# A change to a kernel

A Trainium2 kernel in Tile for eight cores. Each change is traced through the code before it is run; then its result is given, and at the end why.

## The reference

~~~python
import math
import jax, jax.numpy as jnp
from jax import lax
import numpy as np
D_MODEL = 1024
BATCH = 1
SEQ = 512
DEPTH = 1
MIX_WIDTH = D_MODEL
ATTN_WIDTH = D_MODEL // 2
CONV_WIDTH = MIX_WIDTH - ATTN_WIDTH
HEAD_DIM = 64
N_HEADS = ATTN_WIDTH // HEAD_DIM
ROT_DIM = HEAD_DIM // 4
ROPE_THETA = 500000.0
MOBA_BLOCK = 256
MOBA_TOP_K = 3
Q_CHUNK = 64
CONV_WIDTH_K = 31
D_FF = 4 * D_MODEL
EPS = 1e-6
IN_COLS = 3 * ATTN_WIDTH + 2 * CONV_WIDTH
kernel_name = "hybrid_moba_conformer_parallel_heads"
def rms_norm(x, g):
    xf = x.astype(jnp.float32)
    y = xf * lax.rsqrt(jnp.mean(xf * xf, axis=-1, keepdims=True) + EPS)
    return (y * g.astype(jnp.float32)).astype(x.dtype)
def layer_norm(x, g, b):
    xf = x.astype(jnp.float32)
    mu = jnp.mean(xf, axis=-1, keepdims=True)
    var = jnp.mean(jnp.square(xf - mu), axis=-1, keepdims=True)
    y = (xf - mu) * lax.rsqrt(var + EPS)
    return (y * g.astype(jnp.float32) + b.astype(jnp.float32)).astype(x.dtype)
def rope_tables(seq, dtype):
    half = ROT_DIM // 2
    inv_freq = ROPE_THETA ** (-jnp.arange(half, dtype=jnp.float32) * 2.0 / ROT_DIM)
    ang = jnp.arange(seq, dtype=jnp.float32)[:, None] * inv_freq[None, :]
    return jnp.cos(ang).astype(dtype), jnp.sin(ang).astype(dtype)
def partial_rope(x, cos, sin):
    half = ROT_DIM // 2
    x1 = x[..., :half]
    x2 = x[..., half:ROT_DIM]
    rot = jnp.concatenate([x1 * cos - x2 * sin, x2 * cos + x1 * sin], axis=-1)
    return jnp.concatenate([rot, x[..., ROT_DIM:]], axis=-1)
def moba_attention(q, k, v):
    B, H, S, Dh = q.shape
    s_pad = -(-S // MOBA_BLOCK) * MOBA_BLOCK
    padw = ((0, 0), (0, 0), (0, s_pad - S), (0, 0))
    q = jnp.pad(q, padw)
    k = jnp.pad(k, padw)
    v = jnp.pad(v, padw)
    nb = s_pad // MOBA_BLOCK
    k_blk = k.reshape(B, H, nb, MOBA_BLOCK, Dh)
    v_blk = v.reshape(B, H, nb, MOBA_BLOCK, Dh)
    k_mean = jnp.mean(k_blk.astype(jnp.float32), axis=3)
    gate = jnp.einsum('bhsd,bhnd->bhsn', q.astype(jnp.float32), k_mean)
    q_blk = jnp.arange(s_pad) // MOBA_BLOCK
    past = jnp.arange(nb)[None, :] < q_blk[:, None]
    gate = jnp.where(past[None, None], gate, -jnp.inf)
    n_sel = min(MOBA_TOP_K, max(nb - 1, 1))
    _, sel_idx = lax.top_k(gate, n_sel)
    sel_ok = sel_idx < q_blk[None, None, :, None]
    n_chunks = s_pad // Q_CHUNK
    q_c = jnp.moveaxis(q.reshape(B, H, n_chunks, Q_CHUNK, Dh), 2, 0)
    idx_c = jnp.moveaxis(sel_idx.reshape(B, H, n_chunks, Q_CHUNK, n_sel), 2, 0)
    ok_c = jnp.moveaxis(sel_ok.reshape(B, H, n_chunks, Q_CHUNK, n_sel), 2, 0)
    gather = jax.vmap(jax.vmap(lambda blocks, ix: blocks[ix]))
    scale = HEAD_DIM ** -0.5
    def step(args):
        c, qb, ix, ok = args
        start = c * Q_CHUNK
        own = start // MOBA_BLOCK
        k_own = lax.dynamic_index_in_dim(k_blk, own, axis=2, keepdims=False)
        v_own = lax.dynamic_index_in_dim(v_blk, own, axis=2, keepdims=False)
        qpos = start + jnp.arange(Q_CHUNK)
        kpos = own * MOBA_BLOCK + jnp.arange(MOBA_BLOCK)
        own_logits = jnp.einsum('bhqd,bhkd->bhqk', qb, k_own).astype(jnp.float32) * scale
        own_logits = jnp.where((kpos[None, :] <= qpos[:, None])[None, None], own_logits, -jnp.inf)
        k_sel = gather(k_blk, ix)
        v_sel = gather(v_blk, ix)
        sel_logits = jnp.einsum('bhqd,bhqjtd->bhqjt', qb, k_sel).astype(jnp.float32) * scale
        sel_logits = jnp.where(ok[..., None], sel_logits, -jnp.inf)
        sel_logits = sel_logits.reshape(B, H, Q_CHUNK, n_sel * MOBA_BLOCK)
        probs = jax.nn.softmax(jnp.concatenate([sel_logits, own_logits], axis=-1), axis=-1)
        probs = probs.astype(v.dtype)
        p_sel = probs[..., :n_sel * MOBA_BLOCK].reshape(B, H, Q_CHUNK, n_sel, MOBA_BLOCK)
        p_own = probs[..., n_sel * MOBA_BLOCK:]
        return (jnp.einsum('bhqjt,bhqjtd->bhqd', p_sel, v_sel)
                + jnp.einsum('bhqk,bhkd->bhqd', p_own, v_own))
    out = lax.map(step, (jnp.arange(n_chunks), q_c, idx_c, ok_c))
    out = jnp.moveaxis(out, 0, 2).reshape(B, H, s_pad, Dh)
    return out[:, :, :S]
def conformer_conv(u, b_glu, w_dw, b_dw, g_ln, b_ln):
    u = u + b_glu
    a, gte = jnp.split(u, 2, axis=-1)
    h = a * jax.nn.sigmoid(gte)
    h = lax.conv_general_dilated(h, w_dw, window_strides=(1,),
                                 padding=[(CONV_WIDTH_K - 1, 0)],
                                 dimension_numbers=('NWC', 'WIO', 'NWC'),
                                 feature_group_count=CONV_WIDTH) + b_dw
    h = layer_norm(h, g_ln, b_ln)
    return jax.nn.swish(h)
def setup_float32(seed: int = 0) -> dict:
    key = jax.random.key(0)
    ks = jax.random.split(key, 16)
    f32 = jnp.float32
    L = DEPTH
    nrm = lambda k, shape, fan: jax.random.normal(k, shape, f32) * fan ** -0.5
    return {
        "x": jax.random.normal(ks[0], (BATCH, SEQ, D_MODEL), f32),
        "g_mix_norm": 1.0 + 0.02 * jax.random.normal(ks[1], (L, D_MODEL), f32),
        "w_in": nrm(ks[2], (L, D_MODEL, IN_COLS), D_MODEL),
        "b_glu": 0.02 * jax.random.normal(ks[3], (L, 2 * CONV_WIDTH), f32),
        "w_dw": nrm(ks[4], (L, CONV_WIDTH_K, 1, CONV_WIDTH), CONV_WIDTH_K),
        "b_dw": 0.02 * jax.random.normal(ks[5], (L, CONV_WIDTH), f32),
        "g_conv_ln": 1.0 + 0.02 * jax.random.normal(ks[6], (L, CONV_WIDTH), f32),
        "b_conv_ln": 0.02 * jax.random.normal(ks[7], (L, CONV_WIDTH), f32),
        "w_out": nrm(ks[8], (L, MIX_WIDTH, D_MODEL), MIX_WIDTH),
        "g_mlp_norm": 1.0 + 0.02 * jax.random.normal(ks[9], (L, D_MODEL), f32),
        "w_mlp_in": nrm(ks[10], (L, D_MODEL, D_FF), D_MODEL),
        "w_mlp_out": nrm(ks[11], (L, D_FF, D_MODEL), D_FF),
        "g_final": 1.0 + 0.02 * jax.random.normal(ks[12], (D_MODEL,), f32),
    }
def reference_float32(x, g_mix_norm, w_in, b_glu, w_dw, b_dw, g_conv_ln, b_conv_ln,
              w_out, g_mlp_norm, w_mlp_in, w_mlp_out, g_final):
    B, S, _ = x.shape
    cos, sin = rope_tables(S, x.dtype)
    h = x
    for l in range(DEPTH):
        xn = rms_norm(h, g_mix_norm[l])
        proj = xn @ w_in[l]
        q, k, v, u = jnp.split(proj, [ATTN_WIDTH, 2 * ATTN_WIDTH, 3 * ATTN_WIDTH], axis=-1)
        to_heads = lambda t: t.reshape(B, S, N_HEADS, HEAD_DIM).transpose(0, 2, 1, 3)
        q = partial_rope(to_heads(q), cos, sin)
        k = partial_rope(to_heads(k), cos, sin)
        attn = moba_attention(q, k, to_heads(v))
        attn = attn.transpose(0, 2, 1, 3).reshape(B, S, ATTN_WIDTH)
        conv = conformer_conv(u, b_glu[l], w_dw[l], b_dw[l], g_conv_ln[l], b_conv_ln[l])
        mixed = jnp.concatenate([attn, conv], axis=-1)
        h = h + mixed @ w_out[l]
        hn = rms_norm(h, g_mlp_norm[l])
        ff = jnp.square(jax.nn.relu(hn @ w_mlp_in[l]))
        h = h + ff @ w_mlp_out[l]
    return rms_norm(h, g_final)
_drawn_inputs = setup_float32
def setup_float32(seed=0):
    import zlib
    import numpy as np
    out = dict(_drawn_inputs(seed))
    spreads = {}
    factors = {'g_mix_norm': 5.251,
     'b_glu': 17.136,
     'b_dw': 13.095,
     'g_conv_ln': 58.118,
     'b_conv_ln': 22.66,
     'g_mlp_norm': 10.697,
     'g_final': 23.416}
    for name, (base, spread) in spreads.items():
        noise = np.random.default_rng([zlib.crc32(name.encode()), seed]).standard_normal(out[name].shape)
        drawn = base * np.exp(spread * noise) if base else spread * noise
        out[name] = __import__('jax').numpy.asarray(drawn.astype(out[name].dtype))
    for name, factor in factors.items():
        out[name] = (out[name] * factor).astype(out[name].dtype)
    return out
def setup_inputs():
    return {k: jnp.asarray(v).astype(jnp.bfloat16) for k, v in setup_float32(0).items()}
def reference(**inputs):
    out = reference_float32(**{k: v.astype(jnp.float32) for k, v in inputs.items()})
    return jax.tree.map(lambda v: v.astype(jnp.bfloat16), out)
~~~

## The kernel

This version passes the check below. Lines that stand in the diff are not repeated here, as marked.

~~~python
import numpy as np
import ml_dtypes
from concourse import mybir, bass
BF = mybir.dt.bfloat16
F32 = mybir.dt.float32
AF = mybir.ActivationFunctionType
OP = mybir.AluOpType
AX = mybir.AxisListType
G = [list(range(8))]
EPS = 1e-6
# ... lines 11 to 16 stand in the diff
        "b_dw": (None, ALL),
    }
def _consts():
# ... lines 20 to 29 stand in the diff
            for b in range(2):
                k = 30 - 2 * m - b + q
# ... lines 32 to 122 stand in the diff
        for h in range(2):
# ... lines 124 to 178 stand in the diff
                    T.matmul(cp[:, 0:128], lhsT=wd[:, m, :, :].rearrange("p b c -> p (b c)"), rhs=hT[:, s0:s0 + 128],
                             start=(m == 0), stop=(m == 15))
# ... lines 181 to 281 stand in the diff
                    T.matmul(hp[:, 64 * o:64 * o + 64], lhsT=wo[k][:, 128 * o:128 * o + 128], rhs=cm[:, k, :],
                             start=False, stop=False, skip_group_check=True)
            for hf in range(2):
                for o in range(4 * hf, 4 * hf + 4):
                    for k in range(4):
                        T.matmul(hp[:, 64 * o:64 * o + 64], lhsT=wo[4 + k][:, 128 * o:128 * o + 128], rhs=ra[:, k, :],
                                 start=False, stop=(k == 3), skip_group_check=True)
            hpv = hp[:].rearrange("p (o t) -> p o t", o=8)
            hs = [st([128, 4, 64], BF, f"hs{i}") for i in range(2)]
            for hf in range(2):
                V.tensor_tensor(hs[hf][:], hpv[:, 4 * hf:4 * hf + 4, :],
                                gmlp[:, 4 * hf:4 * hf + 4].unsqueeze(2).to_broadcast([128, 4, 64]), OP.mult)
                inc = cc.remote_dma_broadcast_einops(hg[hf][:], hs[hf][:], remote_sem=sems[2 + hf], repeat="R p k t -> S p R k t")
                cc.wait_inc(sems[2 + hf], inc, acquire=[hg[hf][:]])
# ... lines 296 to 306 stand in the diff
            hq = st([128, 128], F32, "hq")
# ... lines 308 to 360 stand in the diff
~~~

## The check

Each version is built for the chip and then run in the instruction-level simulator with its race detector on. The run must end, and the outputs must be finite and agree with the reference within bounds. A version can fail by a data race, a semaphore race, a deadlock, NaN or inf, wrong values, a read of memory that it has not written, or a refusal by the build. The simulator fills memory that was never written with NaN and refuses most reads of bytes that still belong to an earlier tile. Tile gives a tile its slot at its first write; tiles of one tag take their slots in the order in which the code first writes them, while other ready work may be reordered; a deadlock over slots is found when the kernel is built.

## Change 1, to the kernel above

~~~diff
--- before.py
+++ after.py
@@ -11,6 +11,7 @@
 ALL = ("core_a", "core_b", "hbm")
 def input_shard_spec():
     return {
+        "x": (None, ALL, None),
         "w_mlp_in": (None, None, ALL),
         "w_mlp_out": (None, ALL, None),
         "w_dw": (None, None, None, ALL),
@@ -20,10 +21,9 @@
     bf = ml_dtypes.bfloat16
     p = np.arange(128)
     ident = np.eye(128, dtype=np.float32)
+    psel = (p[:, None] % 64 == p[None, :] % 64).astype(np.float32)
+    c0 = np.concatenate([ident, psel], axis=1)
     mask = np.where(p[None, :] <= p[:, None], 0.0, -1e30)
-    sel_e = (p[:, None] == 2 * np.arange(64)[None, :]).astype(np.float32)
-    sel_o = (p[:, None] == 2 * np.arange(64)[None, :] + 1).astype(np.float32)
-    d64 = (p[:, None] % 64 == np.arange(64)[None, :]).astype(np.float32)
     taps = np.zeros((2, 128, 33), np.float32)
     for q in range(2):
         for m in range(16):
@@ -32,91 +32,82 @@
                 if 0 <= k <= 30:
                     taps[q, k, m * 2 + b] = 0.5
         taps[q, 31, 32] = 1.0
+    perm = np.zeros((128, 128), np.float32)
+    for base in (0, 64):
+        for m in range(16):
+            perm[base + (m + 8) % 16, base + m] = 1.0
     win = np.zeros((128, 240), np.float32)
     win[p, 112 + p % 16] = 1.0
-    ssel = (p[:, None] % 16 == p[None, :] % 16).astype(np.float32) / 1024.0
-    gsel = np.zeros((128, 128), np.float32)
-    for cg in range(8):
-        gsel[24 + cg, cg * 16:(cg + 1) * 16] = 1.0
-    bsel = np.zeros((128, 128), np.float32)
-    bsel[32, :] = 1.0
-    one = np.full((128, 128), 1.0 / 512.0, np.float32)
-    c1 = np.concatenate([mask, sel_e, sel_o, d64, taps[0], taps[1], win, ssel, gsel, bsel, one], axis=1)
-    half = 8
-    inv = 500000.0 ** (-np.arange(half, dtype=np.float32) * 2.0 / 16)
+    c1 = np.concatenate([taps[0], taps[1], perm, mask, win], axis=1)
+    inv = 500000.0 ** (-np.arange(8, dtype=np.float32) * 2.0 / 16)
     ang = np.arange(512, dtype=np.float32)[:, None] * inv[None, :].astype(np.float32)
-    cos, sin = np.cos(ang), np.sin(ang)
-    tab = np.concatenate([cos, cos, -sin, sin], axis=1).astype(np.float32)
-    tab = tab.reshape(4, 128, 32).transpose(1, 0, 2).reshape(128, 128)
-    return ident.astype(bf), np.ascontiguousarray(c1).astype(bf), np.ascontiguousarray(tab)
+    cos, sin = np.cos(ang).T, np.sin(ang).T
+    tab = np.stack([np.concatenate([cos, cos]), np.concatenate([-sin, sin])], axis=1)
+    return c0.astype(bf), np.ascontiguousarray(c1).astype(bf), np.ascontiguousarray(tab.reshape(16, 1024)).astype(np.float32)
 def kernel(tc, ins, outs):
     nc = tc.nc
     V, A, T, P, SP = nc.vector, nc.scalar, nc.tensor, nc.gpsimd, nc.sync
-    ident_np, c1_np, tab_np = _consts()
-    d_ident = nc.inline_tensor(ident_np, name="c_ident")
+    c0_np, c1_np, tab_np = _consts()
+    d_c0 = nc.inline_tensor(c0_np, name="c_zero")
     d_c1 = nc.inline_tensor(c1_np, name="c_one")
     d_tab = nc.inline_tensor(tab_np, name="c_tab")
     NC1 = c1_np.shape[1]
     pid = nc.sync.partition_id()
     x = ins["x"]
     out = outs[0]
-    with tc.sbuf_pool(name="sb", bufs=1) as sb, tc.psum_pool(name="pp", bufs=8) as pp:
+    with tc.sbuf_pool(name="sb", bufs=1) as sb, tc.psum_pool(name="pp", bufs=8) as pp, tc.manual_schedule():
         def st(shape, dt, name):
             return sb.tile(shape, dt, name=name, tag=name)
         def ps(name):
             return pp.tile([128, 512], F32, name=name, tag="ps")
         def psb(name):
             return pp.tile([128, 1024], BF, name=name, tag="ps")
+        rx = [st([128, 8, 4, 64], BF, f"rx{i}") for i in range(2)]
         rc = st([128, 4, 64], BF, "rc")
         ra = st([128, 4, 64], BF, "ra")
         hg = [st([128, 8, 4, 64], BF, f"hg{i}") for i in range(2)]
         rp = [st([128, 1024], BF, f"rp{i}") for i in range(4)]
         fo = [st([128, 1024], BF, f"fo{i}") for i in range(4)]
-        ident = st([128, 128], BF, "ident")
+        c0 = st([128, 256], BF, "c0")
         c1 = st([128, NC1], BF, "c1")
-        tab = st([128, 4, 32], F32, "tab")
-        xt = [st([128, 1024], BF, f"x{j}") for j in range(4)]
+        tab = st([128, 2, 512], F32, "tab")
+        xo = st([128, 512], BF, "xo")
         win = st([128, 8, 320], BF, "win")
-        vec = st([128, 128], BF, "vec")
+        vA = st([128, 128], BF, "vA")
+        vB = st([128, 128], BF, "vB")
+        gfin = st([128, 128], BF, "gfin")
         wt = st([128, 192], BF, "wt")
-        xo = st([128, 1024], BF, "xo")
         wo = [st([128, 1024], BF, f"wo{k}") for k in range(8)]
         w1 = [st([128, 4, 512], BF, f"w1{h}") for h in range(2)]
         w2 = [st([128, 1024], BF, f"w2{k}") for k in range(4)]
-        P.memset(vec[:], 0.0)
-        P.memset(wt[:], 0.0)
-        P.memset(xo[:], 0.0)
-        dummy = st([128, 1], F32, "dummy")
-        V.memset(dummy[:], 0.0)
-        nhalf = st([128, 64], F32, "nhalf")
-        P.memset(nhalf[:], -0.5)
-        epst = st([128, 1], F32, "epst")
-        V.memset(epst[:], EPS)
-        A.activation(dummy[:], dummy[:], AF.Exp)
-        A.dma_start(out=ident[:], in_=d_ident[:, :])
-        SP.dma_start(out=xt[0][:], in_=x[0, 0:128, :])
+        LNEXP = "natural_log_exp_and_others"
+        for h in range(2):
+            SP.dma_start(out=xo[64 * h:64 * h + 64, :], in_=x[0, :, 512 * h:512 * h + 512])
+        A.dma_start(out=c0[:], in_=d_c0[:, :])
+        V.memset(vA[:], 0.0)
+        V.memset(vB[:], 0.0)
+        V.memset(wt[:], 0.0)
+        A.dma_start(out=vA[0:8, :], in_=ins["g_mix_norm"][0].rearrange("(k p) -> k p", p=128))
+        A.preload_act_table_set(LNEXP)
         wv = ins["w_in"][0].rearrange("(k p) (g c) -> p k g c", p=128, c=512)
-        for h in range(2):
-            for g in range(5):
-                sg = (2, 1, 0, 3, 4)[g]
-                SP.dma_start(out=win[:, 4 * h:4 * h + 4, g * 64:(g + 1) * 64],
-                             in_=wv[:, 4 * h:4 * h + 4, sg, bass.ds(pid * 64, 64)])
-            SP.dma_start(out=xt[1 + h][:], in_=x[0, 128 * (1 + h):128 * (2 + h), :])
-        SP.dma_start(out=xt[3][:], in_=x[0, 384:512, :])
-        A.dma_start(out=vec[0:8, :], in_=ins["g_mix_norm"][0].rearrange("(k p) -> k p", p=128))
-        A.dma_start(out=c1[:], in_=d_c1[:, :])
-        A.dma_start(out=tab[:], in_=d_tab[:, :].rearrange("p (j c) -> p j c", j=4))
-        A.dma_start(out=vec[8:16, :], in_=ins["g_mlp_norm"][0].rearrange("(k p) -> k p", p=128))
-        A.dma_start(out=vec[16:20, :].rearrange("a (r b) -> a r b", r=8),
-                    in_=ins["g_conv_ln"][0].rearrange("(r a b) -> a r b", a=4, b=16))
-        A.dma_start(out=vec[20:24, :].rearrange("a (r b) -> a r b", r=8),
-                    in_=ins["b_conv_ln"][0].rearrange("(r a b) -> a r b", a=4, b=16))
-        A.dma_start(out=vec[24:32, :], in_=ins["g_final"][:].rearrange("(k p) -> k p", p=128))
-        SP.dma_start(out=vec[32:33, :].rearrange("o (g c) -> o g c", g=2),
-                     in_=ins["b_glu"][:, :].rearrange("o (g c) -> o g c", g=2)[:, :, bass.ds(pid * 64, 64)])
-        A.dma_start(out=wt[0:31, 64:128], in_=ins["w_dw"][0, :, 0, :])
-        A.dma_start(out=wt[31:32, 64:128], in_=ins["b_dw"][:, :])
-        SP.dma_start(out=xo[0:64, :], in_=x[0, bass.ds(pid * 64, 64), :])
+        for h, gs in ((0, ((192, 3), (256, 4))), (1, ((64, 0), (128, 1), (0, 2)))):
+            for dst, g in gs:
+                SP.dma_start(out=win[:, :, dst:dst + 64], in_=wv[:, :, g, bass.ds(pid * 64, 64)])
+            if h == 0:
+                SP.dma_start(out=c1[:], in_=d_c1[:, :])
+                SP.dma_start(out=wt[0:31, 64:128], in_=ins["w_dw"][0, :, 0, :])
+                SP.dma_start(out=wt[31:32, 64:128], in_=ins["b_dw"][:, :])
+                SP.dma_start(out=vB[0:1, :].rearrange("o (g c) -> o g c", g=2),
+                             in_=ins["b_glu"][:, :].rearrange("o (g c) -> o g c", g=2)[:, :, bass.ds(pid * 64, 64)])
+                SP.dma_start(out=vB[8:16, :], in_=ins["g_mlp_norm"][0].rearrange("(k p) -> k p", p=128))
+                SP.dma_start(out=vB[16:20, :].rearrange("a (r b) -> a r b", r=8),
+                             in_=ins["g_conv_ln"][0].rearrange("(r a b) -> a r b", a=4, b=16))
+                SP.dma_start(out=vB[20:24, :].rearrange("a (r b) -> a r b", r=8),
+                             in_=ins["b_conv_ln"][0].rearrange("(r a b) -> a r b", a=4, b=16))
+        P.memset(tab[:, 0, :], 1.0)
+        P.memset(tab[:, 1, :], 0.0)
+        for b in (0, 64):
+            SP.dma_start(out=tab[b:b + 16, :, :], in_=d_tab[:, :].rearrange("d (s t) -> d s t", s=2))
         wov = ins["w_out"][0].rearrange("(h r a b) n -> h a r b n", h=2, r=8, a=4, b=16)
         for k in range(8):
             SP.dma_start(out=wo[k][:], in_=wov[1 - k // 4, k % 4])
@@ -124,55 +115,110 @@
             SP.dma_start(out=w1[h][:], in_=ins["w_mlp_in"][0, 512 * h:512 * h + 512, :].rearrange("(k p) n -> p k n", p=128))
         for k in range(4):
             SP.dma_start(out=w2[k][:], in_=ins["w_mlp_out"][0, 128 * k:128 * k + 128, :])
+        SP.dma_start(out=gfin[:], in_=ins["g_final"][:].rearrange("(g o c) -> g o c", o=1, c=128).to_broadcast([8, 16, 128]))
+        ident, psel_b = c0[:, 0:128], c0[:, 128:256]
         off = [0]
         def cs(n):
             r = c1[:, off[0]:off[0] + n]
             off[0] += n
             return r
-        maskc, sel_e, sel_o, d64 = cs(128), cs(64), cs(64), cs(64)
-        tap0, tap1, winc, ssel_b, gsel, bsel, onec = cs(33), cs(33), cs(240), cs(128), cs(128), cs(128), cs(128)
-        with tc.collective(replica_groups=G, shared_outs=[rc[:], ra[:]] + [t[:] for t in hg + rp + fo], sems=12) as cc:
+        tap0, tap1, perm, maskc, winc = cs(33), cs(33), cs(128), cs(128), cs(240)
+        epst = st([128, 1], F32, "epst")
+        V.memset(epst[:], EPS)
+        onec = st([128, 128], BF, "onec")
+        V.memset(onec[:], 1.0 / 512.0)
+        hT = st([128, 272], BF, "hT")
+        V.memset(hT[:, 0:16], 0.0)
+        kT = st([128, 512], BF, "kT")
+        V.memset(kT[64:128, :], 0.0)
+        vtm = st([128, 4, 128], BF, "vtm")
+        V.memset(vtm[:], 0.0)
+        psel = st([128, 128], F32, "psel")
+        hz = st([128, 8 * 528], BF, "hz")
+        P.memset(hz[:], 0.0)
+        with tc.collective(replica_groups=G, shared_outs=[rc[:], ra[:]] + [t[:] for t in rx + hg + rp + fo], sems=14) as cc:
             sems = cc.sems
+            V.tensor_copy(psel[:], psel_b)
+            sq = st([128, 512], BF, "sq")
+            ms = st([128, 4], F32, "ms")
+            A.activation(sq[:], xo[:], AF.Square, scale=1.0 / 32.0, accum_out=ms[:, 0:1])
             vps = psb("vps")
-            T.transpose(vps[:, 0:128], vec[:], ident[:])
-            vT = st([128, 32], F32, "vT")
-            V.tensor_copy(vT[:], vps[:, 0:32])
-            gmix, gmlp, gcv, bcv = vT[:, 0:8], vT[:, 8:16], vT[:, 16:20], vT[:, 20:24]
-            gcv2 = st([128, 8], F32, "gcv2")
-            V.tensor_scalar(gcv2[:], vT[:, 16:24], 0.5, None, OP.mult)
+            T.transpose(vps[:, 0:128], vA[:], ident)
+            gmix = st([128, 8], F32, "gmix")
+            V.tensor_copy(gmix[:], vps[:, 0:8])
+            mp_ = ps("msps")
+            T.matmul(mp_[:, 0:1], lhsT=psel[:], rhs=ms[:, 0:1], start=True, stop=True)
+            A.activation(ms[:, 1:2], mp_[:, 0:1], AF.Ln, bias=epst[:])
+            A.activation(ms[:, 2:3], ms[:, 1:2], AF.Exp, scale=-0.5)
+            xn = st([128, 512], BF, "xn")
+            V.tensor_scalar(xn[:], xo[:], ms[:, 2:3], None, OP.mult)
+            tp = psb("tp")
+            for b in range(4):
+                T.transpose(tp[:, b * 128:(b + 1) * 128], xn[:, b * 128:(b + 1) * 128], ident)
+            tpv = tp[:, 0:512].rearrange("p (b h t) -> p h b t", b=4, h=2)
+            xs = [st([128, 4, 64], BF, f"xs{i}") for i in range(2)]
+            for h in range(2):
+                V.tensor_tensor(xs[h][:], tpv[:, h], gmix[:, 4 * h:4 * h + 4].unsqueeze(2).to_broadcast([128, 4, 64]), OP.mult)
+                inc = cc.remote_dma_broadcast_einops(rx[h][:], xs[h][:], remote_sem=sems[12 + h], repeat="R p k t -> S p R k t")
+                cc.wait_inc(sems[12 + h], inc, acquire=[rx[h][:]])
+            A.activation(ms[:, 3:4], ms[:, 2:3], AF.Tanh)
+            T.transpose(vps[:, 128:256], vB[:], ident)
+            vT = st([128, 24], F32, "vT")
+            V.tensor_copy(vT[:], vps[:, 128:152])
+            bgl, gmlp = vT[:, 0:1], vT[:, 8:16]
+            lnv = st([128, 8], F32, "lnv")
+            V.tensor_scalar(lnv[:], vT[:, 16:24], 0.5, None, OP.mult)
+            gcv, bcv = lnv[:, 0:4], lnv[:, 4:8]
+            hb = st([128, 1], F32, "hb")
+            V.tensor_scalar(hb[:], bgl, 0.5, None, OP.mult)
             gb = ps("gb")
-            T.matmul(gb[:, 0:128], lhsT=gsel, rhs=vec[:], start=True, stop=False, skip_group_check=True)
-            T.matmul(gb[:, 128:256], lhsT=bsel, rhs=vec[:], start=False, stop=False, skip_group_check=True)
-            T.matmul(gb[:, 256:289], lhsT=wt[:, 64:192], rhs=tap0, start=False, stop=False, skip_group_check=True)
-            T.matmul(gb[:, 256:289], lhsT=wt[:, 0:128], rhs=tap1, start=False, stop=True, skip_group_check=True)
-            gfb = st([128, 256], F32, "gfb")
-            V.tensor_copy(gfb[:], gb[:, 0:256])
-            gfin, bglu = gfb[:, 0:128], gfb[:, 128:256]
+            T.matmul(gb[:, 0:33], lhsT=wt[:, 64:192], rhs=tap0, start=True, stop=False)
+            T.matmul(gb[:, 0:33], lhsT=wt[:, 0:128], rhs=tap1, start=False, stop=True)
             tw = st([128, 33], F32, "tw")
-            V.tensor_copy(tw[:], gb[:, 256:289])
+            V.tensor_copy(tw[:], gb[:, 0:33])
             wd = st([128, 16, 2, 64], BF, "wd")
+            d64 = st([128, 64], BF, "d64")
+            V.tensor_copy(d64[0:64, :], ident[0:64, 0:64])
+            V.tensor_copy(d64[64:128, :], ident[64:128, 64:128])
             for m in range(16):
+                V.tensor_tensor(wd[:, m], d64[:].unsqueeze(1).to_broadcast([128, 2, 64]),
+                                tw[:, 2 * m:2 * m + 2].unsqueeze(2).to_broadcast([128, 2, 64]), OP.mult)
+            pu, pq, pv = ps("pu"), ps("pq"), ps("pv")
+            for h in range(2):
+                for dst, c in ((pu, 192), (pq, 64), (pv, 0)):
+                    for k in range(4):
+                        T.matmul(dst[:], lhsT=win[:, 4 * h + k, c:c + 128], rhs=rx[h][:, :, k, :],
+                                 start=(h == 0 and k == 0), stop=(h == 1 and k == 3))
+            th = st([64, 512], F32, "th")
+            ya = st([64, 512], F32, "ya")
+            for q in range(2):
+                s = slice(256 * q, 256 * q + 256)
+                A.activation(th[:, s], pu[64:128, s], AF.Tanh, scale=0.5, bias=hb[64:128, :])
+                V.tensor_scalar(ya[:, s], pu[0:64, s], vT[0:64, 0:1], None, OP.add)
+                thv = th[:, s].rearrange("c (s b) -> c b s", b=2)
+                yav = ya[:, s].rearrange("c (s b) -> c b s", b=2)
                 for b in range(2):
-                    P.tensor_scalar(wd[:, m, b, :], d64, tw[:, 2 * m + b:2 * m + b + 1], None, OP.mult)
-            ssel = st([128, 128], F32, "ssel")
-            P.tensor_copy(ssel[:], ssel_b)
-            hz = st([128, 8 * 528], BF, "hz")
-            P.memset(hz[:], 0.0)
-            xT = [st([128, 8, 128], BF, f"xT{j}") for j in range(4)]
-            hT = st([128, 272], BF, "hT")
-            V.memset(hT[:, 0:16], 0.0)
-            kvq = [st([128, 256], BF, f"kvq{j}") for j in range(4)]
-            hh = [st([128, 192], BF, f"hh{j}") for j in range(4)]
-            kqT = st([128, 2, 512], BF, "kqT")
-            oT = st([64, 512], BF, "oT")
+                    V.scalar_tensor_tensor(hT[64 * b:64 * b + 64, 16 + 128 * q:144 + 128 * q], thv[:, b], 1.0, yav[:, b], OP.add, OP.mult)
+            qkb = st([128, 512], BF, "qkb")
+            A.activation(qkb[:], pq[:], AF.Copy)
+            A.preload_act_table_set(LNEXP)
+            t1 = st([128, 512], F32, "t1")
+            t2 = st([128, 512], F32, "t2")
+            qT = st([128, 512], BF, "qT")
+            V.tensor_tensor(t1[:], pq[:], tab[:, 0, :], OP.mult)
+            sw = ps("sw")
+            T.matmul(sw[:], lhsT=perm, rhs=qkb[:], start=True, stop=True)
+            V.tensor_tensor(t2[:], sw[:], tab[:, 1, :], OP.mult)
+            V.tensor_tensor(kT[0:64, :], t1[64:128, :], t2[64:128, :], OP.add)
+            V.tensor_tensor(qT[:], t1[:], t2[:], OP.add)
+            vfm = st([128, 512], BF, "vfm")
+            A.activation(vfm[:], pv[:], AF.Copy)
+            vtp = psb("vtp")
+            for j in range(4):
+                T.transpose(vtp[:, 128 * j:128 * j + 128], vfm[:, 128 * j:128 * j + 128], ident)
+            A.activation(vtm[:, :, 0:64], vtp[:, 0:512].rearrange("p (j d) -> p j d", j=4)[:, :, 0:64], AF.Copy)
             cn = st([64, 512], BF, "cn")
-            for j in range(4):
-                P.memset(kvq[j][:, 192:256], 0.0)
-                P.memset(hh[j][:], 0.0)
-            sq = st([128, 1024], BF, "sq")
-            ms = st([128, 8], F32, "ms")
-            rstd = st([128, 4], F32, "rstd")
-            def conv_half(h):
+            for h in range(2):
                 cp = ps("cp")
                 for m in range(16):
                     s0 = 16 + 128 * h - m
@@ -181,101 +227,88 @@
                 cnv = cn[:, 256 * h:256 * h + 256].rearrange("c (s b) -> c b s", b=2)
                 V.tensor_scalar(cnv[:, 0, :], cp[0:64, 0:128], tw[0:64, 32:33], None, OP.add)
                 A.activation(cnv[:, 1, :], cp[64:128, 0:128], AF.Identity, bias=tw[64:128, 32:33])
-            for j in range(4):
-                A.activation(sq[:], xt[j][:], AF.Square, scale=1.0 / 32.0, accum_out=ms[:, j:j + 1])
-                P.tensor_scalar(ms[:, 4 + j:5 + j], ms[:, j:j + 1], EPS, None, OP.add)
-                P.tensor_tensor(rstd[:, j:j + 1], ms[:, 4 + j:5 + j], nhalf[:, 0:1], OP.pow)
-                tp = psb("tp")
-                for k in range(8):
-                    T.transpose(tp[:, k * 128:(k + 1) * 128], xt[j][:, k * 128:(k + 1) * 128], ident[:])
-                tpv = tp[:].rearrange("p (k t) -> p k t", k=8)
-                V.tensor_tensor(xT[j][:, 0:5, :], tpv[:, 0:5, :], gmix[:, 0:5].unsqueeze(2).to_broadcast([128, 5, 128]), OP.mult)
-                for k in range(5, 8):
-                    A.activation(xT[j][:, k, :], tpv[:, k, :], AF.Copy, scale=gmix[:, k:k + 1])
-                pj = ps("pj")
-                for k in range(8):
-                    T.matmul(pj[:, 0:320], lhsT=xT[j][:, k, :], rhs=win[:, k, :], start=(k == 0), stop=(k == 7))
-                r = rstd[:, j:j + 1]
-                ub = st([128, 128], F32, f"ub{j}")
-                V.scalar_tensor_tensor(ub[:], pj[:, 192:320], r, bglu, OP.mult, OP.add)
-                th = st([128, 64], F32, f"th{j}")
-                A.activation(th[:], ub[:, 64:128], AF.Tanh, scale=0.5)
-                V.scalar_tensor_tensor(hh[j][:, 64:128], th[:], 1.0, ub[:, 0:64], OP.add, OP.mult)
-                A.activation(kvq[j][:, 0:192], pj[:, 0:192], AF.Copy, scale=r)
-                pv = pj[:, 64:192].rearrange("p (g d) -> p g d", g=2)
-                t1 = st([128, 2, 16], F32, f"ra{j}")
-                t2 = st([128, 2, 16], F32, f"rb{j}")
-                V.scalar_tensor_tensor(t1[:], pv[:, :, 0:16], r, tab[:, j:j + 1, 0:16].to_broadcast([128, 2, 16]), OP.mult, OP.mult)
-                V.scalar_tensor_tensor(t2[:, :, 0:8], pv[:, :, 8:16], r, tab[:, j:j + 1, 16:24].to_broadcast([128, 2, 8]), OP.mult, OP.mult)
-                V.scalar_tensor_tensor(t2[:, :, 8:16], pv[:, :, 0:8], r, tab[:, j:j + 1, 24:32].to_broadcast([128, 2, 8]), OP.mult, OP.mult)
-                kv = kvq[j][:, 64:192].rearrange("p (g d) -> p g d", g=2)
-                V.tensor_tensor(kv[:, :, 0:16], t1[:], t2[:], OP.add)
-                kp = psb("kp")
-                T.transpose(kp[:, 0:128], kvq[j][:, 64:192], ident[:])
-                T.transpose(kp[:, 128:256], kvq[j][:, 128:256], ident[:])
-                V.tensor_copy(kqT[:, :, 128 * j:128 * j + 128], kp[:, 0:256].rearrange("p (g t) -> p g t", g=2))
-                hp = ps("hp")
-                T.matmul(hp[:, 0:64], lhsT=hh[j][:, 64:192], rhs=sel_e, start=True, stop=False)
-                T.matmul(hp[:, 0:64], lhsT=hh[j][:, 0:128], rhs=sel_o, start=False, stop=True)
-                A.activation(hT[:, 16 + 64 * j:80 + 64 * j], hp[:, 0:64], AF.Copy)
-                if j % 2 == 1:
-                    conv_half(j // 2)
-                n = 128 * (j + 1)
-                sp = ps("sp")
-                T.matmul(sp[:, 0:n], lhsT=kqT[:, 1, 128 * j:n], rhs=kqT[:, 0, 0:n], start=True, stop=False, skip_group_check=True)
-                T.matmul(sp[:, n - 128:n], lhsT=ident[:], rhs=maskc, start=False, stop=True, skip_group_check=True)
-                mx = st([128, 4], F32, f"mx{j}")
-                V.tensor_reduce(mx[:, 0:1], sp[:, 0:n], AX.X, OP.max)
-                V.tensor_scalar(mx[:, 1:2], mx[:, 0:1], -0.125, None, OP.mult)
-                pr = st([128, n], BF, f"pr{j}")
-                A.activation(pr[:], sp[:, 0:n], AF.Exp, bias=mx[:, 1:2], scale=0.125, accum_out=mx[:, 2:3])
-                V.reciprocal(mx[:, 3:4], mx[:, 2:3])
-                dg = st([128, 128], BF, f"dg{j}")
-                V.tensor_scalar(dg[:], ident[:], mx[:, 3:4], None, OP.mult)
-                pt = ps("pt")
-                for kb in range(j + 1):
-                    T.matmul(pt[:, kb * 128:(kb + 1) * 128], lhsT=pr[:, kb * 128:(kb + 1) * 128], rhs=dg[:],
-                             start=(kb == 0), stop=(kb == j), skip_group_check=True)
-                pts = st([128, n], BF, f"pts{j}")
-                V.tensor_copy(pts[:], pt[:, 0:n])
-                op_ = ps("op")
-                for kb in range(j + 1):
-                    T.matmul(op_[:, 0:128], lhsT=kvq[kb][:, 0:128], rhs=pts[:, kb * 128:(kb + 1) * 128],
-                             start=(kb == 0), stop=(kb == j))
-                V.tensor_copy(oT[:, 128 * j:128 * j + 128], op_[0:64, 0:128])
             A2A = "R (a b) (S t) -> S (R b) a t"
             inc = cc.remote_dma_broadcast_einops(rc[:], cn[:], remote_sem=sems[0], rearrange=A2A, sizes={"a": 4, "b": 16, "t": 64})
             cc.wait_inc(sems[0], inc, acquire=[rc[:]])
+            oT = st([64, 512], BF, "oT")
+            mx = [st([128, 4], F32, f"mx{j}") for j in range(4)]
+            pr = [st([128, 128 * (j + 1)], BF, f"pr{j}") for j in range(4)]
+            dg = [st([128, 128], BF, f"dg{j}") for j in range(4)]
+            pts = [st([128, 128 * (j + 1)], BF, f"pts{j}") for j in range(4)]
+            def scores(j):
+                n = 128 * (j + 1)
+                sp = ps("sp")
+                T.matmul(sp[:, 0:n], lhsT=qT[:, 128 * j:n], rhs=kT[:, 0:n], start=True, stop=False, skip_group_check=True)
+                T.matmul(sp[:, n - 128:n], lhsT=ident, rhs=maskc, start=False, stop=True, skip_group_check=True)
+                V.tensor_reduce(mx[j][:, 0:1], sp[:, 0:n], AX.X, OP.max)
+                V.tensor_scalar(mx[j][:, 1:2], mx[j][:, 0:1], -0.125, None, OP.mult)
+                A.activation(pr[j][:], sp[:, 0:n], AF.Exp, bias=mx[j][:, 1:2], scale=0.125, accum_out=mx[j][:, 2:3])
+            def norm(j):
+                V.reciprocal(mx[j][:, 3:4], mx[j][:, 2:3])
+                V.tensor_scalar(dg[j][:], ident, mx[j][:, 3:4], None, OP.mult)
+            def ptrans(j):
+                n = 128 * (j + 1)
+                pt = ps("pt")
+                for kb in range(j + 1):
+                    T.matmul(pt[:, kb * 128:(kb + 1) * 128], lhsT=pr[j][:, kb * 128:(kb + 1) * 128], rhs=dg[j][:],
+                             start=(kb == 0), stop=(kb == j), skip_group_check=True)
+                if j % 2 == 0:
+                    V.tensor_copy(pts[j][:], pt[:, 0:n])
+                else:
+                    A.activation(pts[j][:], pt[:, 0:n], AF.Copy)
+            def pv_mm(j):
+                op_ = ps("op")
+                for kb in range(j + 1):
+                    T.matmul(op_[:, 0:128], lhsT=vtm[:, kb, :], rhs=pts[j][:, kb * 128:(kb + 1) * 128],
+                             start=(kb == 0), stop=(kb == j))
+                V.tensor_copy(oT[:, 128 * j:128 * j + 128], op_[0:64, 0:128])
+            scores(3)
+            scores(2)
+            norm(3)
+            scores(1)
+            norm(2)
+            ptrans(3)
+            scores(0)
+            norm(1)
+            ptrans(2)
+            pv_mm(3)
+            norm(0)
+            ptrans(1)
+            pv_mm(2)
+            ptrans(0)
+            pv_mm(1)
+            pv_mm(0)
             inc = cc.remote_dma_broadcast_einops(ra[:], oT[:], remote_sem=sems[1], rearrange=A2A, sizes={"a": 4, "b": 16, "t": 64})
             cc.wait_inc(sems[1], inc, acquire=[ra[:]])
             lm = ps("lm")
             for a in range(4):
-                T.matmul(lm[:, 0:64], lhsT=onec, rhs=rc[:, a, :], start=(a == 0), stop=(a == 3))
+                T.matmul(lm[:, 0:64], lhsT=onec[:], rhs=rc[:, a, :], start=(a == 0), stop=(a == 3))
             dcv = st([128, 4, 64], F32, "dcv")
             dsq = st([128, 4, 64], BF, "dsq")
-            mean = st([128, 64], F32, "mean")
-            V.tensor_copy(mean[:], lm[:, 0:64])
-            V.tensor_tensor(dcv[:], rc[:], mean[:].unsqueeze(1).to_broadcast([128, 4, 64]), OP.subtract)
-            V.tensor_tensor(dsq[:], dcv[:], dcv[:], OP.mult)
+            V.tensor_tensor(dcv[:], rc[:], lm[:, 0:64].unsqueeze(1).to_broadcast([128, 4, 64]), OP.subtract)
+            A.activation(dsq[:], dcv[:], AF.Square)
+            dgn = st([128, 4, 64], F32, "dgn")
+            V.tensor_tensor(dgn[:], dcv[:], gcv.unsqueeze(2).to_broadcast([128, 4, 64]), OP.mult)
             lv = ps("lv")
             for a in range(4):
-                T.matmul(lv[:, 0:64], lhsT=onec, rhs=dsq[:, a, :], start=(a == 0), stop=(a == 3))
-            lr = st([128, 64], F32, "lr")
-            lvs = st([128, 64], F32, "lvs")
-            A.activation(lvs[:], lv[:, 0:64], AF.Identity, bias=epst[:])
-            P.tensor_tensor(lr[:], lvs[:], nhalf[:], OP.pow)
+                T.matmul(lv[:, 0:64], lhsT=onec[:], rhs=dsq[:, a, :], start=(a == 0), stop=(a == 3))
+            lr = st([128, 2, 64], F32, "lr")
+            A.activation(lr[:, 0], lv[:, 0:64], AF.Ln, bias=epst[:])
+            A.activation(lr[:, 1], lr[:, 0], AF.Exp, scale=-0.5)
+            A.preload_act_table_set("exp_and_others")
             zz = st([128, 4, 64], F32, "zz")
-            V.tensor_tensor(zz[:], dcv[:], lr[:].unsqueeze(1).to_broadcast([128, 4, 64]), OP.mult)
+            V.tensor_tensor(zz[:], dgn[:], lr[:, 1:2].to_broadcast([128, 4, 64]), OP.mult)
+            z2 = st([128, 4, 64], F32, "z2")
+            V.tensor_tensor(z2[:], zz[:], bcv.unsqueeze(2).to_broadcast([128, 4, 64]), OP.add)
             tz = st([128, 4, 64], F32, "tz")
-            z2 = st([128, 4, 64], F32, "z2")
+            A.activation(tz[:], z2[:], AF.Tanh)
             cm = st([128, 4, 64], BF, "cm")
-            for a in range(4):
-                V.tensor_scalar(z2[:, a, :], zz[:, a, :], gcv2[:, a:a + 1], gcv2[:, 4 + a:5 + a], OP.mult, OP.add)
-                A.activation(tz[:, a, :], zz[:, a, :], AF.Tanh, scale=gcv2[:, a:a + 1], bias=gcv2[:, 4 + a:5 + a])
             V.scalar_tensor_tensor(cm[:], tz[:], 1.0, z2[:], OP.add, OP.mult)
+            A.preload_act_table_set(LNEXP)
             hp = ps("hps")
             for o in range(8):
-                T.matmul(hp[:, 64 * o:64 * o + 64], lhsT=xo[:, 128 * o:128 * o + 128], rhs=ident[:, 0:64],
+                b = o % 4
+                T.matmul(hp[:, 64 * o:64 * o + 64], lhsT=xo[:, 128 * b:128 * b + 128], rhs=ident[:, 64 * (o // 4):64 * (o // 4) + 64],
                          start=(o == 0), stop=False, skip_group_check=True)
             for k in range(4):
                 for o in range(8):
@@ -296,11 +329,14 @@
             hzv = hz[:].rearrange("p (c y) -> p c y", y=528)
             A.activation(hzv[:, :, 0:512].rearrange("p c (j i) -> p c j i", i=128)[:, :, :, 0:16],
                          hpv.rearrange("p c (j i) -> p c j i", i=16), AF.Copy)
+            ssel = st([128, 8, 16], F32, "ssel")
+            V.tensor_scalar(ssel[:], winc[:, 112:128].unsqueeze(1).to_broadcast([128, 8, 16]), 1.0 / 1024.0, None, OP.mult)
+            sselm = ssel[:].rearrange("p a b -> p (a b)")
             hc_ps = ps("hc")
             for j in range(4):
                 for c in range(8):
                     o0 = c * 512 + j * 128
-                    T.matmul(hc_ps[:, 128 * j:128 * j + 128], lhsT=hz[:, o0:o0 + 128], rhs=ident[:],
+                    T.matmul(hc_ps[:, 128 * j:128 * j + 128], lhsT=hz[:, o0:o0 + 128], rhs=ident,
                              start=(c == 0 and j == 0), stop=(c == 7), skip_group_check=True)
             hcg = st([128, 4, 128], F32, "hcg")
             V.tensor_copy(hcg[:], hc_ps[:].rearrange("p (j c) -> p j c", j=4))
@@ -308,53 +344,66 @@
             hss = st([128, 4], F32, "hss")
             for j in range(4):
                 A.activation(hq[:], hcg[:, j, :], AF.Square, accum_out=hss[:, j:j + 1])
-            hsp = ps("hsp")
-            T.matmul(hsp[:, 0:4], lhsT=ssel[:], rhs=hss[:], start=True, stop=True)
-            s2 = st([128, 4], F32, "s2")
-            s2a = st([128, 4], F32, "s2a")
-            V.tensor_scalar(s2a[:], hsp[:, 0:4], EPS, None, OP.add)
-            V.reciprocal(s2[:], s2a[:])
             ff = [st([128, 512], BF, f"ff{f}") for f in range(4)]
             fps = [ps(f"fp{f}") for f in range(4)]
             for hf in range(2):
                 for f in range(4):
                     for k in range(4):
-                        T.matmul(fps[f][:], lhsT=w1[hf][:, k, 128 * f:128 * f + 128], rhs=hg[hf][:, :, k, :].rearrange("p r (j i) -> p j r i", i=16),
+                        T.matmul(fps[f][:], lhsT=w1[hf][:, k, 128 * f:128 * f + 128],
+                                 rhs=hg[hf][:, :, k, :].rearrange("p r (j i) -> p j r i", i=16),
                                  start=(hf == 0 and k == 0), stop=(hf == 1 and k == 3))
             for f in range(4):
                 rl = st([128, 512], BF, f"rl{f}")
                 A.activation(rl[:], fps[f][:], AF.Relu)
                 V.tensor_tensor(ff[f][:], rl[:], rl[:], OP.mult)
             outv = out[0].rearrange("(r j i) f -> j r i f", r=8, i=16)
-            for j in range(4):
+            s2 = st([128, 8], F32, "s2")
+            def mlp2(j):
                 mo = st([128, 1024], BF, f"mo{j}")
                 for n in range(2):
                     mp = ps("mp")
                     for f in range(4):
-                        lt = ff[f][:, 128 * j:128 * j + 128]
-                        T.matmul(mp[:], lhsT=lt, rhs=w2[f][:, 512 * n:512 * n + 512], start=(f == 0), stop=(f == 3))
+                        T.matmul(mp[:], lhsT=ff[f][:, 128 * j:128 * j + 128], rhs=w2[f][:, 512 * n:512 * n + 512], start=(f == 0), stop=(f == 3))
                     if n == 0:
                         V.tensor_copy(mo[:, 0:512], mp[:])
                     else:
                         A.activation(mo[:, 512:1024], mp[:], AF.Copy)
                 inc = cc.remote_dma_broadcast_einops(rp[j][:], mo[:], remote_sem=sems[4 + j], rearrange="R (S i) f -> S (R i) f", sizes={"i": 16})
                 cc.wait_inc(sems[4 + j], inc, acquire=[rp[j][:]])
+            fv = [st([128, 128], F32, f"fv{j}") for j in range(4)]
+            fss = [st([128, 4], F32, f"fss{j}") for j in range(4)]
+            def reduce(j):
                 rs = ps("rs")
                 for c in range(8):
                     w0 = (7 - c) * 16
                     T.matmul(rs[:, 0:128], lhsT=winc[:, w0:w0 + 128], rhs=rp[j][:, 128 * c:128 * c + 128],
                              start=(c == 0), stop=(c == 7))
-                fv = st([128, 128], F32, f"fv{j}")
-                V.scalar_tensor_tensor(fv[:], rs[:, 0:128], s2[:, j:j + 1], hcg[:, j, :], OP.mult, OP.add)
+                V.scalar_tensor_tensor(fv[j][:], rs[:, 0:128], s2[:, 4 + j:5 + j], hcg[:, j, :], OP.mult, OP.add)
                 fq = st([128, 128], F32, f"fq{j}")
-                fss = st([128, 4], F32, f"fss{j}")
-                A.activation(fq[:], fv[:], AF.Square, accum_out=fss[:, 0:1])
+                A.activation(fq[:], fv[j][:], AF.Square, accum_out=fss[j][:, 0:1])
+            def final(j):
                 rq = ps("rq")
-                T.matmul(rq[:, 0:1], lhsT=ssel[:], rhs=fss[:, 0:1], start=True, stop=True)
-                A.activation(fss[:, 1:2], rq[:, 0:1], AF.Sqrt, bias=epst[:])
+                T.matmul(rq[:, 0:1], lhsT=sselm, rhs=fss[j][:, 0:1], start=True, stop=True)
+                A.activation(fss[j][:, 1:2], rq[:, 0:1], AF.Ln, bias=epst[:])
+                A.activation(fss[j][:, 2:3], fss[j][:, 1:2], AF.Exp, scale=-0.5)
                 ob = st([128, 128], BF, f"ob{j}")
-                V.reciprocal(fss[:, 2:3], fss[:, 1:2])
-                V.scalar_tensor_tensor(ob[:], fv[:], fss[:, 2:3], gfin, OP.mult, OP.mult)
+                V.scalar_tensor_tensor(ob[:], fv[j][:], fss[j][:, 2:3], gfin[:], OP.mult, OP.mult)
                 inc = cc.remote_dma_broadcast_einops(fo[j][:], ob[:], remote_sem=sems[8 + j], repeat="R (c i) f -> S (R i) (c f)", sizes={"i": 16})
                 cc.wait_inc(sems[8 + j], inc, acquire=[fo[j][:]])
                 SP.dma_start(out=outv[j], in_=fo[j][:])
+            mlp2(0)
+            hsp = ps("hsp")
+            T.matmul(hsp[:, 0:4], lhsT=sselm, rhs=hss[:], start=True, stop=True)
+            V.tensor_scalar(s2[:, 0:4], hsp[:, 0:4], EPS, None, OP.add)
+            V.reciprocal(s2[:, 4:8], s2[:, 0:4])
+            mlp2(1)
+            mlp2(2)
+            reduce(0)
+            mlp2(3)
+            final(0)
+            reduce(1)
+            final(1)
+            reduce(2)
+            final(2)
+            reduce(3)
+            final(3)
~~~

### Trace

1. The diff, in order.
 - `x` becomes sharded on its sequence axis.
 - Constants become c0 (ident, psel), c1 (tap0, tap1, perm, mask, win) and a 16x1024 rope table.
 - `tc.manual_schedule()` is entered.
 - Tiles rx, c0, tab, xo, vA, vB and gfin are new or reshaped.
 - Loads and memsets are reordered.
 - The collective takes rx and 14 semaphores.
 - The norm runs on 64 local tokens, and the normalised x is broadcast to rx.
 - Projection is feature-major, with RoPE by a permutation matmul.
 - Attention is split into helpers run in a skewed order.
 - The layer norm uses Ln and Exp.
 - The residual matmul indexes xo by halves.
 - ssel is made from winc.
 - The second MLP is split into mlp2, reduce and final.

2. Input and xo. Each core holds x as [1,64,1024]. `x[0, :, 512 * h:512 * h + 512]` is [64,512] and goes to partitions 64h..64h+63, so xo[128,512] is fully written. Square with scale 1/32 and `accum_out=ms[:, 0:1]` gives half a row's mean square. psel[p,q] is 1 where p%64 == q%64, so the matmul adds the two halves on both partitions. Ln with bias epst, then Exp at -0.5, gives rstd. Column 3 of ms is a Tanh nobody reads.

3. Does the transposed layout match w_in's k? Block b of xn transposes to feature p by column (h,t), feature 512h+128b+p, so k = 4h+b. `gmix[:, 4 * h:4 * h + 4]` fits. For h=1, b=3, k=7. The broadcast `R p k t -> S p R k t` fills rx[h] as [128,8,4,64], and `rx[h][:, :, k, :]` is 512 tokens in rank order, 64r+t. This is the shard order, and the same pattern serves hg. It agrees.

4. Semaphores. rc and ra use 0 and 1, hg 2 and 3, rp 4..7, fo 8..11, rx 12 and 13. With `sems=14` each has one send and one wait with `acquire`; no index is shared, and each destination buffer receives one exchange.

5. Projection. win columns: v at 0, q at 64, k at 128, a at 192, gate at 256. pu takes 192:320, pq 64:192, pv 0:128. start falls at h=0,k=0 and stop at h=1,k=3, each in its own bank. The five DMAs write all 320 columns.

6. Gate and hT. `th` reads pu[64:128] with bias hb[64:128], half of b_glu's gate part. `ya` adds vT[0:64,0:1], the a part. For q=1, b=1, token 256+2s+1 lands in hT[64:128, 144+s], the end being 272. Columns 0:16 are memset. The least start is 16-15=1, so the convolution reads only written bytes. The two SBUF inputs of `scalar_tensor_tensor` both start at partition 0, so the two-quadrant hazard named in the Trainium skill's VectorE page does not arise; for `kT[0:64, :]` both inputs start at 64.

7. Is tw still right with the new gb? The tap matmuls now sit at columns 0:33, the first with start=True. wt is memset and its rows 0:32 loaded. d64 copies ident's two diagonal blocks, and wd multiplies d64 by tw[2m+b], as the removed Pool loop did.

8. RoPE. perm makes sw[base+m] = qk[base+(m+8)%16]. Row 0 is x1*cos - x2*sin; row 8 is x2*cos + x1*sin. Other rows have table values 1 and 0. The Pool memsets fill tab before the DMAs overwrite 0:16 and 64:80, on the same tile, so Tile orders them. kT[64:128] is zero, so k in qT's lower half adds nothing. c1's slice order 33,33,128,128,240 matches its concatenation.

9. Attention. scores(0) uses n=128, scores(3) n=512. Mask, exponent, diagonal and transposed probabilities keep their shapes. vtm is zeroed, then columns 0:64 of each block come from vtp; its upper output rows are not read. With two blocks and one selected, causal attention over all 512 keys is what the reference gives.

10. Could fixed program order and eight PSUM slots deadlock? Write order is vps, msps, tp, gb, pu, pq, pv, sw, vtp, cp, cp, sp3, sp2, sp1, pt3, sp0, pt2, op3 and so on. vtp needs the slot of an earlier tile; even vps's last reader, `V.tensor_copy(vT[:], vps[:, 128:152])`, stands earlier. Each helper reads its tile inside itself, so eight tiles back is always consumed by earlier lines. At the tail, hps, hc and four fps are read before mlp2(0). SP waits only on V and Pool memsets, none of which waits on SP.

11. Can cores wait on each other in the tail? All issue mlp2(0), mlp2(1), mlp2(2), then reduce(0), mlp2(3), final(0). Each wait's send is earlier in the same order on every core, so no cycle forms.

12. Same-bank accesses. ACT and VectorE both read pq, and also pu in different quadrants; PE writes vps[:,128:256] after VectorE reads gmix. The pairs lie within one tile, which Tile's bank tracking serialises. No Pool operand is in PSUM, and each VectorE instruction has at most one PSUM tensor input (`dcv` reads rc and lm; `t1` reads pq and tab).

13. Layer norm: dgn is 0.5*g*d, z2 is 0.5*(g*d*r+b), and (1+tanh(z2))*z2 is swish. `lr[:, 1:2]` broadcasts from [128,1,64]. Residual: for o=5, b=1 and ident columns 64:128 select xo rows 64..127, feature 640+p, correct.

14. Is the gfin DMA's shape, [8,16,128] into [128,128], legal? The unchanged store `out=outv[j], in_=fo[j][:]` pairs [8,16,1024] with [128,1024], so dimensions need not match one for one. Row 16g+i receives g_final[128g+c], as gsel once gave. ssel from winc[:,112:128] is p%16==b over 1024, repeated eight times, equal to the removed constant.

15. s2[:,4:8] is written before reduce(0), and reduce reads 4+j. final's Ln and Exp take a positive mean square. `preload_act_table_set` names sets listed by the Trainium skill's ScalarE page; that tanh is in `exp_and_others` is stated there. Whether the call accepts each position is not shown.

16. Forecast: no fault is established. The riskiest new access is the projection's read of rx, written by peers; `cc.wait_inc(sems[12 + h], inc, acquire=[rx[h][:]])` closes it. What remains is the builder's treatment of manual scheduling and table preloads.

Verdict before the run: it passes the check (chance of passing: 80 in 100).

### Result

The version passed the check.

## Why change 1 passed

A near version produced NaN or inf:

~~~text
concourse.bass_interp.WorkerFailure: Worker process crashed during simulation: 1 (exit code 1), 2 (exit code 1), 3 (exit code 1), 4 (exit code 1), 5 (exit code 1), 6 (exit code 1), 7 (exit code 1)
Worker 1 raised bass_rust.NonfiniteError: dt.float32@z2_460_set:[[256, 128], [1, 256]]_acted has 2015 nonfinite elements, 6.1492919921875%
(The other workers' errors are in this exception's `raised`, and on stderr.)
~~~

From that version to this one:

~~~diff
--- before.py
+++ after.py
@@ -166,5 +166,8 @@
             vT = st([128, 24], F32, "vT")
             V.tensor_copy(vT[:], vps[:, 128:152])
-            bgl, gmlp, gcv, bcv = vT[:, 0:1], vT[:, 8:16], vT[:, 16:20], vT[:, 20:24]
+            bgl, gmlp = vT[:, 0:1], vT[:, 8:16]
+            lnv = st([128, 8], F32, "lnv")
+            V.tensor_scalar(lnv[:], vT[:, 16:24], 0.5, None, OP.mult)
+            gcv, bcv = lnv[:, 0:4], lnv[:, 4:8]
             hb = st([128, 1], F32, "hb")
             V.tensor_scalar(hb[:], bgl, 0.5, None, OP.mult)
@@ -293,16 +296,14 @@
             A.activation(lr[:, 0], lv[:, 0:64], AF.Ln, bias=epst[:])
             A.activation(lr[:, 1], lr[:, 0], AF.Exp, scale=-0.5)
+            A.preload_act_table_set("exp_and_others")
             zz = st([128, 4, 64], F32, "zz")
             V.tensor_tensor(zz[:], dgn[:], lr[:, 1:2].to_broadcast([128, 4, 64]), OP.mult)
             z2 = st([128, 4, 64], F32, "z2")
             V.tensor_tensor(z2[:], zz[:], bcv.unsqueeze(2).to_broadcast([128, 4, 64]), OP.add)
-            ez = st([128, 256], F32, "ez")
-            A.activation(ez[:], z2[:].rearrange("p a t -> p (a t)"), AF.Exp, scale=-1.0)
-            sd = st([128, 256], F32, "sd")
-            V.tensor_scalar(sd[:], ez[:], 1e30, 1.0, OP.min, OP.add)
-            sr = st([128, 256], F32, "sr")
-            V.reciprocal(sr[:], sd[:])
+            tz = st([128, 4, 64], F32, "tz")
+            A.activation(tz[:], z2[:], AF.Tanh)
             cm = st([128, 4, 64], BF, "cm")
-            V.tensor_tensor(cm[:].rearrange("p a t -> p (a t)"), z2[:].rearrange("p a t -> p (a t)"), sr[:], OP.mult)
+            V.scalar_tensor_tensor(cm[:], tz[:], 1.0, z2[:], OP.add, OP.mult)
+            A.preload_act_table_set(LNEXP)
             hp = ps("hps")
             for o in range(8):
~~~

The easiest place to break was the swish after the layer norm. `g_conv_ln` is multiplied by 58.118, so z2 is large in both signs.

The near version computed `A.activation(ez[:], z2[:]..., AF.Exp, scale=-1.0)` on the full, unhalved z2. Float32 exp overflows once its argument passes about 88.7, so strongly negative z2 gives inf. The message reports 2015 nonfinite elements in the activation of z2, over 128 x 256 = 32768, which is 6.149 %. The later `V.tensor_scalar(sd[:], ez[:], 1e30, 1.0, OP.min, OP.add)` would have clamped inf, but the check stops at the activation's own output. That an intermediate value already counts is shown by the message; the stated check says only that a version fails by NaN or inf. On a chip the clamp might have made the result finite; not run.

The passing version halves gain and bias in lnv, so z2 holds half the pre-activation. It uses `A.activation(tz[:], z2[:], AF.Tanh)`, which lies within -1 and 1 for any finite z2. `V.scalar_tensor_tensor(cm[:], tz[:], 1.0, z2[:], OP.add, OP.mult)` then gives (tanh(y/2)+1)·y/2 = y·sigmoid(y), exactly swish. The kernel before the change was protected likewise, by Tanh with halved gcv2.

The other Exp calls are bounded: scores subtract the row maximum, and the rstd ones act on a log with EPS added.

The trace in hindsight. The forecast was right. Step 13 decided it on the algebra: it shows that tanh on the halved value gives swish, but it never asked about range, which is where the near version failed. Step 16 named the read of rx as the riskiest access instead.

Step 10 is false in "SP waits only on V and Pool memsets": SP also issues `SP.dma_start(out=outv[j], in_=fo[j][:])`, which waits for the peers' data under `acquire=[fo[j][:]]`. No cycle follows, since those sends precede it.

The pass settles, for the build and simulator, step 15's doubt over `preload_act_table_set` and step 16's over manual scheduling. Both had been left as unknown builder behaviour.

To carry over. When a sigmoid or swish is rewritten, find the range of the activation's argument from the input scales and check that its direct output stays finite; a clamp in the next instruction comes too late for a check on each output.
